# A change to a kernel

A Trainium2 kernel in raw Bass. Each change is traced through the code before it is run; then its result is given, and at the end why.

## The inputs

From the reference program:

~~~python
D_MODEL = 1024
BATCH = 1
SEQ = 1024
DEPTH = 1
N_MIXERS = 4
EPS = 1e-6
CONV_WIDTH = 31
HGRN_EXPAND = 128
HGRN_HEADS = D_MODEL // HGRN_EXPAND
HGRN_CHUNK = 64
POOL_WINDOWS = (2, 4, 8, 16)
POOL_GROUPS = len(POOL_WINDOWS)
POOL_DIM = D_MODEL // POOL_GROUPS
SB_HEADS = 16
SB_HEAD_DIM = D_MODEL // SB_HEADS
SB_BLOCK = 128
MOE_GROUPS = 4
MOE_EXPERTS_PER_GROUP = 8
MOE_EXPERTS = MOE_GROUPS * MOE_EXPERTS_PER_GROUP
MOE_TOP_K = 2
MOE_HIDDEN = D_MODEL // 2
MOE_BLOCK = 128
ATT_HEADS = 8
ATT_KV_HEADS = 2
ATT_HEAD_DIM = 128
ATT_GROUP = ATT_HEADS // ATT_KV_HEADS
ROPE_THETA = 500000.0
ROPE_FRACTION = 4
IDX_HEADS = 4
IDX_DIM = 64
TOPK_MAX = 256
Q_BLOCK = 128
SSM_EXPAND = 2
SSM_D_INNER = SSM_EXPAND * D_MODEL
SSM_HEAD_DIM = 64
SSM_HEADS = SSM_D_INNER // SSM_HEAD_DIM
SSM_GROUPS = 4
SSM_STATE = 128
SSM_CONV = 4
SSM_CHUNK = 128
N_BRANCHES = 2
ATT_Q_DIM = ATT_HEADS * ATT_HEAD_DIM
ATT_KV_DIM = ATT_KV_HEADS * ATT_HEAD_DIM
IDX_ROT_DIM = IDX_DIM // ROPE_FRACTION
def setup_inputs(seed=0):
    out = dict(first_inputs(seed))
    for name, value in second_inputs(seed + 1).items():
        if name != "x":
            out[name + "_2"] = value
    return out
def setup_inputs(seed=0):
    import zlib
    import numpy as np
    out = dict(_drawn_inputs(seed))
    spreads = {}
    factors = {'ada_b': 2.866,
     'norm_mix_g': 4.386,
     'norm_ffn_g': 2.873,
     'conv_b_in': 8.0,
     'conv_b_dw': 7.505,
     'conv_ln_g': 4.34,
     'conv_ln_b': 8.0,
     'moe_b_rg': 8.0,
     'moe_b_re': 8.0,
     'ada_b_2': 8.0,
     'q_norm_g_2': 8.0,
     'k_norm_g_2': 8.0,
     'idx_k_ln_g_2': 8.0,
     'idx_k_ln_b_2': 154.79,
     'conv_b_2': 8.0,
     'd_skip_2': 5.383,
     'ssm_norm_g_2': 3.398}
    for name, (base, spread) in spreads.items():
        noise = np.random.default_rng([zlib.crc32(name.encode()), seed]).standard_normal(out[name].shape)
        drawn = base * np.exp(spread * noise) if base else spread * noise
        out[name] = jnp.asarray(drawn.astype(out[name].dtype))
    for name, factor in factors.items():
        out[name] = (out[name] * factor).astype(out[name].dtype)
    return out
~~~

## The kernel

This version passes the check below. Parts that the changes do not touch are left out, as marked.

~~~python
import numpy as np
from contextlib import ExitStack
import concourse.bass as bass
from concourse import mybir
F32 = mybir.dt.float32
I32 = mybir.dt.int32
U32 = mybir.dt.uint32
BF16 = mybir.dt.bfloat16
F16 = mybir.dt.float16
ALU = mybir.AluOpType
ACT = mybir.ActivationFunctionType
AX = mybir.AxisListType
P = 128
D = 1024
S = 1024
KC = D // P
TT = S // P
HALF = 512
EPS = 1e-6
CONV = 31
GROUPS, PER_GROUP = 4, 8
EXPERTS = GROUPS * PER_GROUP
FFN = D // 2
SLOT_BLOCKS = 2 * S // P + EXPERTS
HEADS, KV_HEADS, HD = 8, 2, 128
IDX_HEADS, IDX_DIM = 4, 64
TOPK = 256
SSM_INNER, SSM_HEADS, SSM_HD, SSM_GROUPS, SSM_N, SSM_CONV = 2048, 32, 64, 4, 128, 4
HPG = SSM_HEADS // SSM_GROUPS
GW = HPG * SSM_HD
BIG = 1.0e30
W_UP = 256.0
# ... lines 33 to 37 left out
PV_AT, PV_N = {}, 0
# ... lines 39 to 54 left out
def zero_fill(k, eng, zeros, done):
    first, parts = 2 * S // P, 4
    n = (SLOT_BLOCKS - first) // parts
    for i in range(parts):
        a = (first + i * n) * P
        eng.dma_start(k.slot_out[a:a + n * P, :].rearrange("(b p) d -> p b d", p=P),
                      zeros.unsqueeze(1).to_broadcast([P, n, D])).then_inc(done, 16)
    return 16 * parts
class Core:
    def __init__(self, nc, ctx, ins):
        self.nc, self.ctx, self.ins, self.sems = nc, ctx, ins, []
    def sb(self, name, shape, dtype=F32, ctx=None):
        return (ctx or self.ctx).enter_context(self.nc.sbuf_tensor(name, shape, dtype))
    def ps(self, name, shape, dtype=F32, ctx=None):
        return (ctx or self.ctx).enter_context(self.nc.psum_tensor(name, shape, dtype))
    def sem(self, name):
        self.sems.append(self.nc.alloc_semaphore(name))
        return self.sems[-1]
# ... lines 73 to 78 left out
    def pv(self, name, i=0, n=1):
        at = PV_AT[name] + i
        return self.params[:, at:at + n]
def chain(eng, sem):
    count = [0]
    def step(ins):
        count[0] += 1
        ins.then_inc(sem, 1)
        eng.wait_ge(sem, count[0])
    return step
def product(nc, out, lhsT, rhs, start, stop):
    (lh, ll), (rh, rl) = lhsT, rhs
# ... lines 91 to 95 left out
def modulation_stage(k):
# ... lines 97 to 100 left out
    with ExitStack() as ctx:
# ... lines 102 to 108 left out
        dve_step = k.sem("mod_dve_step")
# ... lines 110 to 120 left out
        def _(act):
# ... lines 122 to 126 left out
            nc.scalar.activation(csilu[:, 1, :], k.pv("c_2", 0, KC), ACT.Silu).then_inc(c_ready, 1)
        @block.vector
        def _(dve):
            step = chain(dve, dve_step)
            dve.wait_ge(c_ready, 1)
            for j in range(n1 + n2):
# ... lines 133 to 135 left out
                for c in range(KC):
                    src, scale = ring[:, j % slots, c, :], csilu[:, int(j >= n1), c:c + 1]
# ... lines 138 to 166 left out
def norm_transpose_stage(k, name, src, gain, shift, normed_dram=None, raw_dram=None):
    nc = k.nc
    with ExitStack() as ctx:
# ... lines 170 to 176 left out
        dve_step, stored = k.sem(f"{name}_dve_step"), k.sem(f"{name}_stored")
        block = ctx.enter_context(nc.Block())
        groups = KC * 2
        def at(g):
            return g // 2, slice(g % 2 * HALF, (g % 2 + 1) * HALF)
        @block.scalar
        def _(act):
            for t in range(TT):
                nc.scalar.activation(normed[:, t, :], src[:, t, :], ACT.Square,
                                     accum_out=ss[:, t:t + 1]).then_inc(squared, 1)
            act.wait_ge(var_ready, 1)
            nc.scalar.activation(ss[:, :], ss[:, :], ACT.Sqrt).then_inc(std_ready, 1)
            for g in range(groups):
                act.wait_ge(full_out, g + 1)
                c, span = at(g)
                nc.scalar.copy(k.hT[:, 0, c, span], full[:, g % 4]).then_inc(high_out, 1)
        @block.vector
        def _(dve):
# ... lines 195 to 202 left out
            for g in range(groups):
                dve.wait_ge(transposed, g + 1)
                c, span = at(g)
# ... lines 206 to 211 left out
        def _(pool):
            for g in range(groups):
                c, span = at(g)
# ... lines 215 to 230 left out
        if normed_dram is not None:
            @block.sync
            def _(sp):
                for t in range(TT):
                    sp.wait_ge(normed_ready, t + 1)
                    sp.dma_start(normed_dram[t * P:(t + 1) * P, :], normed[:, t, :]).then_inc(stored, 16)
                sp.wait_ge(stored, 16 * TT)
        if raw_dram is not None:
            @block.sync
            def _(sp):
                sp.dma_start(raw_dram.rearrange("(t p) d -> p t d", p=P), src[:, :, :]).then_inc(stored, 16)
                sp.wait_ge(stored, 16)
def high_part(nc, out, w):
    return nc.scalar.activation(out, w, ACT.Copy, scale=W_UP)
def low_part(nc, out, w, high):
    return nc.vector.scalar_tensor_tensor(out, in0=w, scalar=W_UP, in1=high, op0=ALU.mult, op1=ALU.subtract)
def conv_stage(k):
    nc, ins = k.nc, k.ins
    pad = CONV - 1
    with ExitStack() as ctx:
# ... lines 251 to 254 left out
        sig = k.sb("csig", [P, 2, S], ctx=ctx)
        pool_sum = k.sb("cpool_sum", [P, S], ctx=ctx)
        tap = k.sb("ctap", [P, 2, S], ctx=ctx)
        acc = [[k.ps(f"c{n}{i}", [P, S], ctx=ctx) for i in range(2)] for n in "ag"]
        w_in = [k.sem(f"cw_in{i}") for i in range(2)]
        mm_done, sig_done, u_done, conv_done = k.sem("c_mm"), k.sem("c_sig"), k.sem("c_u"), k.sem("c_conv")
        pads, tap_done, tap_added, dve_step = k.sem("c_pads"), k.sem("c_tap"), k.sem("c_tap_added"), k.sem("c_dve")
# ... lines 262 to 290 left out
        def _(act):
# ... lines 292 to 297 left out
            for i in range(KC):
# ... lines 299 to 303 left out
                nc.scalar.activation(sig[:, i % 2], acc[1][i % 2][:, :], ACT.Sigmoid, scale=1.0 / W_UP,
                                     bias=k.pv("conv_b_in", KC + i)).then_inc(sig_done, 1)
                act.wait_ge(u_done, i + 1)
                for j in range(pool_taps):
# ... lines 308 to 310 left out
                    nc.scalar.activation(tap[:, n % 2], u[:, i % 2, j:j + S], ACT.Copy,
                                         scale=w_down[:, i * CONV + j:i * CONV + j + 1]).then_inc(tap_done, 1)
# ... lines 313 to 328 left out
        def _(dve):
# ... lines 330 to 332 left out
            nc.vector.tensor_scalar(b_up[:, :], k.pv("conv_b_in", 0, KC), W_UP, None, ALU.mult).then_inc(pads, 1)
# ... lines 334 to 342 left out
            for i in range(KC):
# ... lines 344 to 348 left out
                nc.vector.scalar_tensor_tensor(
                    u[:, i % 2, pad:pad + S], in0=acc[0][i % 2][:, :], scalar=b_up[:, i:i + 1],
                    in1=sig[:, i % 2], op0=ALU.add, op1=ALU.mult).then_inc(u_done, 1)
# ... lines 352 to 362 left out
def conv_norm_stage(k):
    nc, ins = k.nc, k.ins
    with ExitStack() as ctx:
# ... lines 366 to 369 left out
        var_sb, std_done, scaled, activated, high, dve_step = (
# ... lines 371 to 408 left out
        def _(act):
# ... lines 410 to 417 left out
            for n, (h, c) in enumerate(pieces):
                act.wait_ge(scaled, n + 1)
                nc.scalar.activation(y(h, c), y(h, c), ACT.Silu, bias=k.pv("conv_ln_b", c),
                                     scale=k.pv("conv_ln_g", c)).then_inc(activated, 1)
# ... lines 422 to 426 left out
def token_projection_stage(k, name, actT, gate_cols, out_dram=None, x_from=None):
    nc, w = k.nc, k.next_w
    with ExitStack() as ctx:
        ws = k.sb(f"{name}_ws", [P, 2, KC, D], F16, ctx=ctx)
        gate = k.sb(f"{name}_gate", [P, D], ctx=ctx)
        gated = k.sb(f"{name}_gated", [P, 2, D], ctx=ctx)
        gate_ps = k.ps(f"{name}_gate_ps", [P, D], ctx=ctx)
        acc = [k.ps(f"{name}_ps{i}", [P, D], ctx=ctx) for i in range(3)]
        gate_mm, gate_sb, high, low = (k.sem(f"{name}_{n}") for n in ("gate_mm", "gate_sb", "high", "low"))
        mm_done, gated_done, added, stored = (k.sem(f"{name}_{n}") for n in ("mm", "gated_done", "added", "stored"))
# ... lines 437 to 439 left out
        def _(sp):
            if x_from is not None:
                sp.dma_start(k.x_tok[:, :, :], x_from.rearrange("(t p) d -> p t d", p=P)).then_inc(x_in, 16)
            if out_dram is not None:
                for t in range(TT):
                    sp.wait_ge(added, t + 1)
                    sp.dma_start(out_dram[t * P:(t + 1) * P, :], k.x_tok[:, t, :]).then_inc(stored, 16)
                sp.wait_ge(stored, 16 * TT)
# ... lines 448 to 473 left out
        def _(act):
# ... lines 475 to 478 left out
            nc.scalar.activation(gate[:, :], gate_ps[:, :], ACT.Copy, scale=1.0 / W_UP).then_inc(gate_sb, 1)
# ... lines 480 to 499 left out
def router_stage(k):
    nc, ins = k.nc, k.ins
    NL = GROUPS + EXPERTS
    with ExitStack() as ctx:
        sb = lambda n, s, d=F32: k.sb(f"r_{n}", s, d, ctx=ctx)
# ... lines 505 to 508 left out
        oh1, oh2, mask = sb("oh1", [P, TT, EXPERTS]), sb("oh2", [P, TT, EXPERTS]), sb("mask", [P, TT, EXPERTS])
        goh, gex = sb("goh", [P, TT, GROUPS]), sb("gex", [P, TT, GROUPS])
        c1, m1, m2, e2, gp = (sb(n, [P, TT]) for n in ("c1", "m1", "m2", "e2", "gp"))
        cnt, nb, cum, start, one = (sb(n, [P, EXPERTS]) for n in ("cnt", "nb", "cum", "start", "one"))
# ... lines 513 to 524 left out
        mask_ready, pos_done, dest_ready, zero_sb, zeroed, scattered, tab_in, tab_done, dve_step = (
# ... lines 526 to 555 left out
                nc.tensor.matmul(pos_ps[:, t, :], lhsT=k.const("before"), rhs=mask[:, t, :],
                                 start=t == 0, stop=True)
# ... lines 558 to 573 left out
        def _(dve):
# ... lines 575 to 608 left out
            v.tensor_tensor(mask[:, :, :], oh1[:, :, :], oh2[:, :, :], ALU.add).then_inc(mask_ready, 1)
# ... lines 610 to 651 left out
def experts_stage(k):
# ... lines 653 to 655 left out
    least = 2 * S // P // 2
    with ExitStack() as ctx:
        sb = lambda n, s, d=F32: k.sb(f"m_{n}", s, d, ctx=ctx)
# ... lines 659 to 667 left out
        g_in, u_in, d_in, x_in, y_stored = (two(n) for n in ("g_in", "u_in", "d_in", "x_in", "y_stored"))
# ... lines 669 to 673 left out
        def count(eng):
            return eng.value_load(k.pairs[0:1, 0:1], min_val=least - 3, max_val=SLOT_BLOCKS // 2 - 3) + 3
        @block.sync
        def _(sp):
            pairs = count(sp)
            def load(v, b, first):
# ... lines 680 to 683 left out
                sp.dma_start(wg[:, b], ins["moe_w_gate"][bass.ds(e, 1)].rearrange("e (c p) n -> p (e c) n", p=P)) \
                    .then_inc(g_in[b], 16)
# ... lines 686 to 719 left out
        def _(pe):
# ... lines 721 to 727 left out
            def G(n, b, r, first=False):
                pe.wait_ge(xt_sb, n + 1)
                pe.wait_ge(g_in[b], 16 * r + 16)
# ... lines 731 to 790 left out
        def _(act):
            pairs = count(act)
            def silu(n, first=False):
# ... lines 794 to 796 left out
                nc.scalar.activation(sg[:, :], g_ps[:, :], ACT.Silu).then_inc(sg_done, 1)
# ... lines 798 to 875 left out
def combine_stage(k):
    nc, ins = k.nc, k.ins
    with ExitStack() as ctx:
        sb = lambda n, s, d=F32: k.sb(f"b_{n}", s, d, ctx=ctx)
# ... lines 880 to 884 left out
        gate_mm, gate_sb, f_in, summed, added, squared, var, std, dve_step = (k.sem(f"b_{n}") for n in (
# ... lines 886 to 915 left out
        def _(act):
            act.wait_ge(gate_mm, 1)
            nc.scalar.copy(gate[:, :], gate_ps[:, :]).then_inc(gate_sb, 1)
            for t in range(TT):
# ... lines 920 to 922 left out
                nc.scalar.activation(sq[:, t % 2], k.x_tok[:, t, :], ACT.Square,
                                     accum_out=ss[:, t:t + 1]).then_inc(squared, 1)
# ... lines 925 to 927 left out
        def _(dve):
            step = chain(dve, dve_step)
# ... lines 930 to 950 left out
def alloc_routing(k, ctx):
# ... lines 952 to 954 left out
    k.block_expert = k.sb("block_expert", [P, SLOT_BLOCKS], I32, ctx=ctx)
    k.pairs = k.sb("pairs", [P, 1], I32, ctx=ctx)
    k.normed_dram = k.nc.dram_tensor("normed_tokens", (S, D), F32, kind="Internal").ap()
    k.table_dram = k.nc.dram_tensor("slot_table", (SLOT_BLOCKS * P, 1), F32, kind="Internal").ap()
    k.slot_out = k.nc.dram_tensor("slot_out", (SLOT_BLOCKS * P, D), F32, kind="Internal").ap()
QK_HEADS = HEADS + KV_HEADS
TOKEN_COLS = 1536 + 356
ROPE_A, ROPE_I = HD // 4 // 2, IDX_DIM // 4 // 2
def qkv_stage(k):
# ... lines 964 to 970 stand in the diff
        lnr = sb("lnr", [P, 2, IDX_DIM])
        pos_i, pos = sb("pos_i", [P, TT], I32), sb("pos", [P, TT])
        nf = ROPE_A + ROPE_I
        freq, ang, turns = sb("freq", [P, nf]), sb("ang", [P, TT, nf]), sb("turns", [P, TT, nf])
        sin, cos = sb("sin", [P, TT, nf]), sb("cos", [P, TT, nf])
        ss, mu = sb("ss", [P, 2, QK_HEADS + 1]), sb("mu", [P, 2])
# ... lines 977 to 984 left out
        sq_done, var, std, scaled, gained, ready, ang_ready, trig, dve_step, pool_step = (k.sem(f"q_{n}") for n in (
            "sq_done", "var", "std", "scaled", "gained", "ready", "ang_ready", "trig", "dve_step", "pool_step"))
# ... lines 987 to 1003 left out
        def _(pe):
# ... lines 1005 to 1016 left out
            for t in range(TT):
                for n, (a, b) in enumerate(spans):
                    w_n = w_q[:, :, :, a:b] if n < 2 else w_rest[:, :, :, a - S:b - S]
                    if t:
                        pe.wait_ge(raw_done, 5 * (t - 1) + evac[n])
                    for c in range(KC):
# ... lines 1023 to 1025 left out
                        last = product(nc, mm[n][:, 0:b - a], part(k.hT, c, slice(t * P, (t + 1) * P)),
# ... lines 1027 to 1032 left out
        def _(act):
            for c in range(KC):
                act.wait_ge(w_in[c % 2], 16 * (c // 2 + 1))
                high_part(nc, w_q[:, 0, c, :], raw[:, c % 2, 0:S])
                high_part(nc, w_rest[:, 0, c, 0:rest], raw[:, c % 2, S:TOKEN_COLS]).then_inc(high, 1)
# ... lines 1038 to 1040 left out
            def out(t):
                span = slice(t * P, (t + 1) * P)
# ... lines 1043 to 1056 left out
            for t in range(TT):
                if t >= 2:
                    act.wait_ge(tr_done, 4 * (t - 1))
                for n, (a, b) in enumerate(spans):
                    act.wait_ge(mm_done, 4 * t + n + 1)
                    if n == 2:
                        nc.scalar.activation(raw[:, t % 2, a:a + 256], mm[n][:, 0:256], ACT.Copy,
                                             scale=1.0 / W_UP).then_inc(raw_done, 1)
                        nc.scalar.activation(k.v_tok[:, t, :], mm[n][:, 256:512], ACT.Copy,
                                             scale=1.0 / W_UP).then_inc(raw_done, 1)
                    else:
                        nc.scalar.activation(raw[:, t % 2, a:b], mm[n][:, 0:b - a], ACT.Copy,
                                             scale=1.0 / W_UP).then_inc(raw_done, 1)
# ... lines 1070 to 1090 left out
        def _(dve):
            step = chain(dve, dve_step)
            v = nc.vector
            for c in range(KC):
                dve.wait_ge(high, c + 1)
                low_part(nc, w_q[:, 1, c, :], raw[:, c % 2, 0:S], w_q[:, 0, c, :])
                low_part(nc, w_rest[:, 1, c, 0:rest], raw[:, c % 2, S:TOKEN_COLS],
                         w_rest[:, 0, c, 0:rest]).then_inc(low, 1)
# ... lines 1099 to 1102 left out
            step(v.tensor_scalar(turns[:, :, :], ang[:, :, :], float(1 / (2 * np.pi)), None, ALU.mult))
# ... lines 1104 to 1106 left out
            c2 = float(np.float32(np.round((2 * np.pi - c1) * 2 ** 21) / 2 ** 21))
            for part in (c1, c2, 2 * np.pi - c1 - c2):
                step(v.scalar_tensor_tensor(ang[:, :, :].rearrange("p t f -> p (t f)"),
                                            in0=turns[:, :, :].rearrange("p t f -> p (t f)"), scalar=float(-part),
# ... lines 1111 to 1116 left out
            v.tensor_scalar(cos[:, :, :], cos[:, :, :], -1.0, float(np.pi / 2), ALU.mult, ALU.add).then_inc(ang_ready, 1)
            dve.wait_ge(trig, 1)
            def rope(x, heads, half, at, t):
                cs = cos[:, t, at:at + half].unsqueeze(1).to_broadcast([P, heads, half])
                sn = sin[:, t, at:at + half].unsqueeze(1).to_broadcast([P, heads, half])
# ... lines 1122 to 1129 left out
            for t in range(TT):
# ... lines 1131 to 1136 left out
                step(v.tensor_scalar(k.widx[:, t, :], r[:, 1856:1860], float(IDX_HEADS ** -0.5 * IDX_DIM ** -0.5),
# ... lines 1138 to 1156 left out
                rope(qi, IDX_HEADS, ROPE_I, ROPE_A, t)
                if t >= 2:
                    dve.wait_ge(tr_done, 4 * (t - 1))
                step(v.tensor_copy(kd[:, s], kc_[:, s].unsqueeze(1).to_broadcast([P, 2, IDX_DIM])))
                dve.wait_ge(gained, 2 * t + 2)
                rope(heads, QK_HEADS, ROPE_A, 0, t)
                dve.sem_inc(ready, 1)
def causal(b):
    n = (b + 1) * P
    return n, b * (b + 1) // 2 * P
# ... lines 1167 to 1195 stand in the diff
                n, _ = causal(b)
                for h in range(IDX_HEADS):
                    m = i * IDX_HEADS + h
                    if m >= 2:
                        pe.wait_ge(relu, m - 1)
                    rows = slice(IDX_DIM * (h % 2), IDX_DIM * (h % 2 + 1))
# ... lines 1202 to 1205 left out
                    last.then_inc(sc_done, 1)
                for j in share[i]:
                    pe.wait_ge(high, j + 1)
                    pe.wait_ge(low, j + 1)
                    if j >= 2:
                        pe.wait_ge(pj_out, j - 1)
                    for a in range(0, S, HALF):
                        for c in range(KC):
                            last = product(nc, pj_ps[j % 2][:, a:a + HALF], part(ws, j % 2, c),
                                           part(k.hT, c, slice(a, a + HALF)), c == 0, c == KC - 1)
                    last.then_inc(pj_done, 1)
        @block.scalar
        def _(act):
            def split(j):
                act.wait_ge(w_in[j % 2], 16 * (j // 2 + 1))
                high_part(nc, w[:, j % 2], w[:, j % 2]).then_inc(scaled, 1)
                if j >= 2:
                    act.wait_ge(pj_done, j - 1)
                act.wait_ge(scaled, j + 1)
                nc.scalar.copy(ws[:, 0, j % 2], w[:, j % 2]).then_inc(high, 1)
            split(0)
            for i, b in enumerate(blocks):
                n, _ = causal(b)
# ... lines 1229 to 1246 stand in the diff
                pool.wait_ge(high, j + 1)
                nc.gpsimd.tensor_tensor(ws[:, 1, j % 2], w[:, j % 2], ws[:, 0, j % 2], ALU.subtract) \
                    .then_inc(low, 1)
# ... lines 1250 to 1272 stand in the diff
            step = chain(dve, dve_step)
            v = nc.vector
            dve.wait_ge(fut, 1)
            for b in range(first):
                n, at = causal(b)
# ... lines 1278 to 1292 stand in the diff
    with ExitStack() as ctx:
        sb = lambda n, s, d=F32: k.sb(f"a_{n}", s, d, ctx=ctx)
        sm, pT = sb("sm", [P, 2, S]), sb("pT", [P, 2, S])
        mx, nb, rs = sb("mx", [P, 2]), sb("nb", [P, 2]), sb("rs", [P, 2])
        s_ps = [k.ps(f"a_s{i}", [P, S], ctx=ctx) for i in range(2)]
        t_ps = k.ps("a_t", [P, S], ctx=ctx)
        o_ps = [k.ps(f"a_o{i}", [P, P], ctx=ctx) for i in range(2)]
        s_done, masked, neg, exped, scaled, t_done, t_out, o_done, o_out, dve_step = (k.sem(f"a_{n}") for n in (
            "s_done", "masked", "neg", "exped", "scaled", "t_done", "t_out", "o_done", "o_out", "dve_step"))
        jobs = [(b, h) for b in range(TT) for h in range(HEADS)]
        block = ctx.enter_context(nc.Block())
        @block.tensor
        def _(pe):
            def scores(m):
                b, h = jobs[m]
                n, _ = causal(b)
                if m >= 2:
                    pe.wait_ge(masked, m - 1)
                for a in range(0, n, HALF):
                    e = min(n, a + HALF)
                    last = nc.tensor.matmul(s_ps[m % 2][:, a:e], lhsT=k.qT[:, h, b * P:(b + 1) * P],
                                            rhs=k.kT[:, h // (HEADS // KV_HEADS), a:e], start=True, stop=True)
                last.then_inc(s_done, 1)
            def transposes(m):
                b, h = jobs[m]
# ... lines 1318 to 1324 left out
            def values(m):
                b, h = jobs[m]
# ... lines 1327 to 1334 left out
            for m in range(-2, len(jobs)):
                if m + 2 < len(jobs):
                    scores(m + 2)
                if 0 <= m + 1 < len(jobs):
# ... lines 1339 to 1342 left out
        def _(act):
            def exps(m):
                n, _ = causal(jobs[m][0])
                act.wait_ge(neg, m + 1)
                nc.scalar.activation(sm[:, m % 2, 0:n], sm[:, m % 2, 0:n], ACT.Exp, bias=nb[:, m % 2:m % 2 + 1],
                                     scale=scale, accum_out=rs[:, m % 2:m % 2 + 1]).then_inc(exped, 1)
            for m in range(-2, len(jobs)):
                if 0 <= m + 1 < len(jobs):
                    n, _ = causal(jobs[m + 1][0])
# ... lines 1352 to 1355 left out
                if m + 2 < len(jobs):
                    exps(m + 2)
        @block.vector
        def _(dve):
            step = chain(dve, dve_step)
            v = nc.vector
            def out(m):
                b, h = jobs[m]
                dve.wait_ge(o_done, m + 1)
                z = k.z_att[:, h, b * P:(b + 1) * P]
                nc.vector.tensor_tensor(z, o_ps[m % 2][:, :], z, ALU.mult).then_inc(o_out, 1)
            def mask(m):
                n, at = causal(jobs[m][0])
# ... lines 1369 to 1372 left out
                v.tensor_tensor_reduce(out=sm[:, s, 0:n], in0=s_ps[s][:, 0:n], in1=k.bias[:, at:at + n], scale=1.0,
                                       scalar=-3.0e38, op0=ALU.add, op1=ALU.max,
                                       accum_out=mx[:, s:s + 1]).then_inc(masked, 1)
                dve.wait_ge(masked, m + 1)
                v.tensor_scalar(nb[:, s:s + 1], mx[:, s:s + 1], -scale, None, ALU.mult).then_inc(neg, 1)
            def normalise(m):
                n, _ = causal(jobs[m][0])
# ... lines 1380 to 1383 left out
            for m in range(-2, len(jobs)):
                if 0 <= m + 1 < len(jobs):
                    normalise(m + 1)
                if m + 2 < len(jobs):
                    mask(m + 2)
                if m >= 0:
                    out(m)
def branch_att_stage(k):
    nc, ins = k.nc, k.ins
    with ExitStack() as ctx:
# ... lines 1394 to 1399 stand in the diff
        stored = k.sem("ba_stored")
        block = ctx.enter_context(nc.Block())
        @block.sync
        def _(sp):
            for j in range(KC):
                if j >= 2:
# ... lines 1406 to 1414 stand in the diff
            for j in range(KC):
                pe.wait_ge(high, j + 1)
                pe.wait_ge(low, j + 1)
                if j >= 2:
                    pe.wait_ge(out, j - 1)
                for c in range(KC):
# ... lines 1421 to 1423 left out
                    for a in range(0, S, HALF):
                        last = product(nc, acc[j % 2][:, a:a + HALF], part(ws, j % 2, c),
                                       part(oT, c, slice(a, a + HALF)), c == 0, c == KC - 1)
                last.then_inc(done, 1)
        @block.scalar
        def _(act):
            def split(j):
                act.wait_ge(w_in[j % 2], 16 * (j // 2 + 1))
                if j >= 2:
                    act.wait_ge(done, j - 1)
                high_part(nc, ws[:, 0, j % 2], w[:, j % 2]).then_inc(high, 1)
            nc.scalar.copy(oT[:, 0, 0, :], k.z_att[:, 0, :]).then_inc(o_high, 1)
            split(0)
            for c in range(1, KC):
                nc.scalar.copy(oT[:, 0, c, :], k.z_att[:, c, :]).then_inc(o_high, 1)
# ... lines 1439 to 1441 left out
        def _(dve):
# ... lines 1443 to 1446 left out
            for c in range(KC):
                dve.wait_ge(o_high, c + 1)
                nc.vector.tensor_tensor(oT[:, 1, c, :], k.z_att[:, c, :], oT[:, 0, c, :], ALU.subtract).then_inc(o_low, 1)
                if c == 0:
                    split(0)
            for j in range(KC):
# ... lines 1453 to 1460 stand in the diff
        sb = lambda n, s=(P, TT, SSM_HEADS), d=F32: k.sb(f"d_{n}", list(s), d, ctx=ctx)
        rows = sb("rows", (P, 2, SSM_HEADS))
        x, u, w1, lnw, eq = sb("x"), sb("u"), sb("w1"), sb("lnw"), sb("eq")
        sums = [k.ps(f"d_ps{i}", [P, TT, SSM_HEADS], ctx=ctx) for i in range(3)]
        r_in, a_done, absx, exped, plus, logged, adt_ready, summed, expsum, dve_step = (k.sem(f"d_{n}") for n in (
            "r_in", "a_done", "absx", "exped", "plus", "logged", "adt_ready", "summed", "expsum", "dve_step"))
# ... lines 1467 to 1473 left out
        def _(act):
# ... lines 1475 to 1481 left out
            for src, dst in zip(sums, (k.e_cum, k.e_after, k.e_all)):
                last = nc.scalar.activation(dst[:, :, :], src[:, :, :], ACT.Exp)
            last.then_inc(expsum, 1)
        @block.tensor
        def _(pe):
            pe.wait_ge(adt_ready, 1)
            for n, tri in enumerate(("upto", "after", "ones")):
# ... lines 1489 to 1492 left out
        def _(dve):
            step = chain(dve, dve_step)
# ... lines 1495 to 1505 left out
            step(v.tensor_scalar(eq[:, :, :], w1[:, :, :], 0.0, None, ALU.is_equal))
# ... lines 1507 to 1519 left out
def ssm_inputs_stage(k, g):
# ... lines 1521 to 1523 left out
    with ExitStack() as ctx:
        sb = lambda n, s, d=F32: k.sb(f"i{g}_{n}", s, d, ctx=ctx)
# ... lines 1526 to 1531 left out
        pads, pj_done, u_done, conv, act_done, tr_done, tr_out, dve_step, high, low = (
            k.sem(f"i{g}_{n}") for n in ("pads", "pj_done", "u_done", "conv", "act_done", "tr_done",
# ... lines 1534 to 1555 left out
        def _(pe):
# ... lines 1557 to 1565 left out
            for j in range(6):
# ... lines 1567 to 1574 left out
                last.then_inc(pj_done, 1)
# ... lines 1576 to 1617 left out
        def _(act):
            def split(j):
                act.wait_ge(w_in[j % 2], 16 * (j // 2 + 1))
                if j >= 2:
                    act.wait_ge(pj_done, j - 1)
                high_part(nc, ws[:, 0, j % 2], w[:, j % 2]).then_inc(high, 1)
            def activate(j):
                act.wait_ge(conv, j + 1)
                nc.scalar.activation(dsts[j], dsts[j], ACT.Silu, bias=k.pv("conv_b_2", tiles[j])).then_inc(act_done, 1)
            def out(j):
                for h in range(2):
                    act.wait_ge(tr_done, 2 * j + h + 1)
                    dst = k.x_ssm[:, 4 * h:4 * h + 4, j * P:(j + 1) * P] if j < 4 else k.B_tok[:, 4 * h:4 * h + 4, :]
                    nc.scalar.copy(dst, tr[h][:, :].rearrange("p (t q) -> p t q", q=P)).then_inc(tr_out, 1)
            split(0)
            for j in range(6):
# ... lines 1634 to 1638 left out
                act.wait_ge(pj_done, j + 1)
                if j >= 2:
                    act.wait_ge(conv, j - 1)
                nc.scalar.activation(u[:, j % 2, pad:pad + S], pj[j % 2][:, :], ACT.Copy,
                                     scale=1.0 / W_UP).then_inc(u_done, 1)
# ... lines 1644 to 1649 left out
            for t in range(TT):
                act.wait_ge(z_done, t + 1)
                nc.scalar.activation(k.z_ssm[:, t, :], z_ps[t % 2][:, :], ACT.Silu, scale=1.0 / W_UP).then_inc(z_out, 1)
def ssm_scan_stage(k, g):
    nc, ins = k.nc, k.ins
    heads = slice(g * HPG, (g + 1) * HPG)
    with ExitStack() as ctx:
        sb = lambda n, s, d=F32: k.sb(f"y{g}_{n}", s, d, ctx=ctx)
# ... lines 1658 to 1675 left out
        jobs = [(m, a) for a in (0, HALF) for m in range(KC)]
# ... lines 1677 to 1682 left out
        def accumulate(dve, j):
            m, a = jobs[j]
            dst = k.y_ssm[:, m, a:a + HALF]
            dve.wait_ge(q["br_done"], j + 1)
            if g == 0:
                nc.vector.tensor_scalar(dst, bank(j), 1.0 / W_UP, None, ALU.mult).then_inc(q["br_out"], 1)
# ... lines 1689 to 1711 left out
        def _(pe):
            def segments(t):
                span = slice(t * P, (t + 1) * P)
# ... lines 1715 to 1750 left out
            for t in range(TT + 2):
                s = t % 2
                span = slice(t * P, (t + 1) * P)
# ... lines 1754 to 1779 left out
        def _(act):
# ... lines 1781 to 1787 left out
            for t in range(TT + 2):
                if t + 1 < TT:
                    decay(t + 1)
                if 1 <= t <= TT:
                    act.wait_ge(q["gated"], t)
                    nc.scalar.activation(sq[:, :], k.z_ssm[:, t - 1, :], ACT.Square,
                                         accum_out=ss[:, t - 1:t]).then_inc(q["squared"], 1)
                    act.wait_ge(q["squared"], t)
                    nc.scalar.activation(ss[:, t - 1:t], ss[:, t - 1:t], ACT.Sqrt, bias=eps[:, :],
                                         scale=1.0 / GW).then_inc(q["std"], 1)
# ... lines 1798 to 1801 left out
                if t < 4:
                    if t == 0:
                        act.wait_ge(k.w_branch_in, 16)
                    nc.scalar.activation(ws[:, 0, t], w[:, t], ACT.Copy, scale=gain[:, t:t + 1]).then_inc(q["w_high"], 1)
        @block.vector
        def _(dve):
# ... lines 1808 to 1810 left out
            v.tensor_scalar(gain[:, :], k.pv("ssm_norm_g_2", 4 * g, 4), W_UP, None, ALU.mult).then_inc(q["small"], 1)
            dve.wait_ge(q["small"], 2)
            for t in range(TT + 2):
                s = t % 2
                if t < TT:
# ... lines 1816 to 1845 left out
                    v.tensor_tensor(z, z, y[:, :], ALU.mult).then_inc(q["gated"], 1)
                    dve.wait_ge(q["gated"], t + 1)
# ... lines 1848 to 1866 left out
def merge_stage(k):
    nc, ins = k.nc, k.ins
    with ExitStack() as ctx:
        w = k.sb("mg_w", [P, 2, KC, P], ctx=ctx)
        ws = k.sb("mg_ws", [P, 2, 2, KC, P], F16, ctx=ctx)
        sig, att = k.sb("mg_sig", [P, 2, S], ctx=ctx), k.sb("mg_att", [P, KC, S], ctx=ctx)
        att_in = [k.sem(f"mg_att_in{j}") for j in range(KC)]
        acc = [k.ps(f"mg_ps{i}", [P, S], ctx=ctx) for i in range(2)]
        w_in = [k.sem(f"mg_w_in{i}") for i in range(2)]
        done, out, mul, added, high, low, m_high, m_low = (k.sem(f"mg_{n}") for n in (
# ... lines 1877 to 1879 left out
        def _(sp):
            for j in range(KC):
# ... lines 1882 to 1885 left out
                sp.dma_start(att[:, j, :], k.att_dram[j]).then_inc(att_in[j], 16)
# ... lines 1887 to 1889 left out
        def _(pe):
            for j in range(KC):
# ... lines 1892 to 1895 left out
                for a in range(0, S, HALF):
                    for c in range(KC):
                        last = product(nc, acc[j % 2][:, a:a + HALF], part(ws, j % 2, c),
                                       part(k.hT, c, slice(a, a + HALF)), c == 0, c == KC - 1)
                last.then_inc(done, 1)
        @block.scalar
        def _(act):
            def split(j):
                act.wait_ge(w_in[j % 2], 16 * (j // 2 + 1))
                if j >= 2:
                    act.wait_ge(done, j - 1)
                high_part(nc, ws[:, 0, j % 2], w[:, j % 2]).then_inc(high, 1)
            split(0)
            for j in range(KC):
                if j + 1 < KC:
                    split(j + 1)
                act.wait_ge(done, j + 1)
                if j >= 2:
                    act.wait_ge(added, j - 1)
                nc.scalar.activation(sig[:, j % 2], acc[j % 2][:, :], ACT.Sigmoid, scale=1.0 / W_UP).then_inc(out, 1)
                act.wait_ge(added, j + 1)
                nc.scalar.copy(k.merged[:, 0, j, :], att[:, j, :]).then_inc(m_high, 1)
        @block.vector
        def _(dve):
# ... lines 1920 to 1924 left out
            for j in range(KC):
# ... lines 1926 to 1928 left out
                nc.vector.tensor_tensor(sig[:, j % 2], sig[:, j % 2], k.y_ssm[:, j, :], ALU.mult).then_inc(mul, 1)
                dve.wait_ge(mul, j + 1)
                dve.wait_ge(att_in[j], 16)
                nc.vector.tensor_tensor(att[:, j, :], att[:, j, :], sig[:, j % 2], ALU.add).then_inc(added, 1)
                dve.wait_ge(m_high, j + 1)
                nc.vector.tensor_tensor(k.merged[:, 1, j, :], att[:, j, :], k.merged[:, 0, j, :], ALU.subtract)
def mixer_program(nc, ins, out):
    with ExitStack() as ctx:
# ... lines 1937 to 1940 left out
        k.att_dram = nc.dram_tensor("gated_att", (KC, P, S), F32, kind="Internal").ap()
        k.hT = k.sb("hT", [P, 2, KC, S], F16)
        with ExitStack() as first:
            k.x_tok = k.sb("x_tok", [P, TT, D], ctx=first)
            alloc_routing(k, first)
            modulation_stage(k)
            with ExitStack() as c:
# ... lines 1948 to 1958 left out
            combine_stage(k)
            norm_transpose_stage(k, "two", k.x_tok, k.gain[:, 2 * KC:3 * KC], k.mod[:, 6 * KC:7 * KC],
                                 raw_dram=k.x_dram)
        k.clear_semaphores()
        second_block(k, out)
def second_block(k, out):
# ... lines 1965 to 1978 stand in the diff
    k.clear_semaphores()
    with ExitStack() as s:
        k.y_ssm = k.sb("y_ssm", [P, KC, S], ctx=s)
        with ExitStack() as grp:
            k.dt, k.adt, k.e_cum, k.e_after, k.e_all = (
                k.sb(n, [P, TT, SSM_HEADS], ctx=grp) for n in ("dt", "adt", "e_cum", "e_after", "e_all"))
# ... lines 1985 to 1989 left out
            k.w_group, k.ws_group = k.sb("w_group", [P, KC, GW], ctx=grp), k.sb("ws_group", [P, 2, KC, GW], F16, ctx=grp)
            k.yT = k.sb("yT", [P, 2, 4, S], F16, ctx=grp)
# ... lines 1992 to 1996 left out
        k.merged = k.sb("merged", [P, 2, KC, S], F16, ctx=s)
# ... lines 1998 to 2047 left out
~~~

## The check

Each version is built for the chip and then run in the instruction-level simulator with its race detector on. The run must end, and the outputs must be finite and agree with the reference within bounds. A version can fail by a data race, a semaphore race, a deadlock, NaN or inf, wrong values, a read of memory that it has not written, or a refusal by the build. The simulator fills memory that was never written with NaN and refuses most reads of bytes that still belong to an earlier tile.

## Change 1, to the kernel above

~~~diff
--- before.py
+++ after.py
@@ -964,7 +964,7 @@
     nc, ins = k.nc, k.ins
     with ExitStack() as ctx:
         sb = lambda n, s, d=F32: k.sb(f"q_{n}", s, d, ctx=ctx)
-        w_q, w_rest = (x[:, :, :].bitcast(F16).rearrange("p c (s n) -> p s c n", s=2) for x in (k.g_att, k.z_att))
+        w_q, w_rest = (x[:, :, :].bitcast(F16).rearrange("p c (s n) -> p s c n", s=2) for x in (k.ws_q, k.z_att))
         raw = sb("raw", [P, 2, TOKEN_COLS])
         sq = sb("sq", [P, QK_HEADS * HD])
         gq = sb("gq", [P, 2, HD])
@@ -1167,29 +1167,41 @@
 def select_stage(k):
     nc, ins = k.nc, k.ins
     first = TOPK // P
-    NEVER = -3.0e38
     with ExitStack() as ctx:
         sb = lambda n, s, d=F32: k.sb(f"s_{n}", s, d, ctx=ctx)
         w, scaled = sb("w", [P, 2, KC, P]), k.sem("s_scaled")
         ws = sb("ws", [P, 2, 2, KC, P], F16)
         high, low = k.sem("s_high"), k.sem("s_low")
-        rl, work, best = sb("rl", [P, 2, S]), sb("work", [P, 2, S]), sb("best", [P, 2, 8])
+        blocks = list(range(first, TT))
+        work_at = [sum(P * (b + 1) for b in blocks[:i]) for i in range(len(blocks) + 1)]
+        rl, work, sig = sb("rl", [P, 2, S]), sb("work", [P, work_at[-1]]), sb("sig", [P, 2, S])
+        mask, ties, rank = sb("mask", [P, S], BF16), sb("ties", [P, S]), sb("rank", [P, S])
+        found, cand, kept = (sb(n, [P, len(blocks)], I32) for n in ("found", "cand", "kept"))
+        count, room = sb("count", [P, len(blocks)]), sb("room", [P, len(blocks)])
         future = sb("future", [P, P])
         sc_ps = [k.ps(f"s_sc{i}", [P, S], ctx=ctx) for i in range(2)]
         pj_ps = [k.ps(f"s_pj{i}", [P, S], ctx=ctx) for i in range(2)]
         w_in = [k.sem(f"s_w_in{i}") for i in range(2)]
-        pj_done, pj_out, sc_done, relu, used, scored, picked, fut, dve_step, pool_step = (k.sem(f"s_{n}") for n in (
-            "pj_done", "pj_out", "sc_done", "relu", "used", "scored", "picked", "fut", "dve_step", "pool_step"))
-        blocks = list(range(first, TT))
-        jobs = [(dst, func, n) for dst, func in ((k.z_att, ACT.Silu), (k.g_att, ACT.Sigmoid)) for n in range(KC)]
-        share = [range(16 * i // len(blocks), 16 * (i + 1) // len(blocks)) for i in range(len(blocks))]
+        pj_done, pj_out, sc_done, relu, used, scored, counted, fut, dve_step = (k.sem(f"s_{n}") for n in (
+            "pj_done", "pj_out", "sc_done", "relu", "used", "scored", "counted", "fut", "dve_step"))
+        stored, relu_sb = [k.sem(f"s_stored{n}") for n in range(2)], k.sem("s_relu_sb")
+        groups = [range(0, 1), range(1, 3), range(3, 6)]
+        share = [range(2 * KC * i // len(blocks), 2 * KC * (i + 1) // len(blocks)) for i in range(len(blocks))]
         block = ctx.enter_context(nc.Block())
         @block.sync
         def _(sp):
-            for j in range(len(jobs)):
+            for j in range(2 * KC):
                 if j >= 2:
                     sp.wait_ge(low, j - 1)
                 sp.dma_start(w[:, j % 2], ins["w_gates"][j]).then_inc(w_in[j % 2], 16)
+                if j >= KC + 2:
+                    sp.wait_ge(pj_out, j - 1)
+                    sp.dma_start(k.att_dram[j - KC - 2], sig[:, j % 2]).then_inc(stored[j % 2], 16)
+            for j in range(2 * KC, 2 * KC + 2):
+                sp.wait_ge(pj_out, j - 1)
+                sp.dma_start(k.att_dram[j - KC - 2], sig[:, j % 2]).then_inc(stored[j % 2], 16)
+            for n in range(2):
+                sp.wait_ge(stored[n], 16 * KC // 2)
         @block.tensor
         def _(pe):
             for i, b in enumerate(blocks):
@@ -1229,18 +1241,23 @@
                 for h in range(IDX_HEADS):
                     m = i * IDX_HEADS + h
                     act.wait_ge(sc_done, m + 1)
-                    if m >= 2:
-                        act.wait_ge(used, m - 1)
+                    if m >= 2 and (m - 2) % IDX_HEADS:
+                        act.wait_ge(used, m - 2 - (m - 2) // IDX_HEADS)
                     nc.scalar.activation(rl[:, m % 2, 0:n], sc_ps[m % 2][:, 0:n], ACT.Relu).then_inc(relu, 1)
+                    act.wait_ge(relu, m + 1)
+                    dst = work[:, work_at[i]:work_at[i + 1]] if h == 0 else rl[:, m % 2, 0:n]
+                    nc.scalar.activation(dst, rl[:, m % 2, 0:n], ACT.Copy,
+                                         scale=k.widx[:, b, h:h + 1]).then_inc(relu_sb, 1)
                 for j in share[i]:
-                    dst, func, n_ = jobs[j]
-                    if j + 1 < len(jobs):
+                    if j + 1 < 2 * KC:
                         split(j + 1)
                     act.wait_ge(pj_done, j + 1)
-                    nc.scalar.activation(dst[:, n_, :], pj_ps[j % 2][:, :], func, scale=1.0 / W_UP).then_inc(pj_out, 1)
+                    if j >= KC + 2:
+                        act.wait_ge(stored[j % 2], 16 * ((j - KC) // 2))
+                    dst, func = (k.z_att[:, j, :], ACT.Silu) if j < KC else (sig[:, j % 2], ACT.Sigmoid)
+                    nc.scalar.activation(dst, pj_ps[j % 2][:, :], func, scale=1.0 / W_UP).then_inc(pj_out, 1)
         @block.gpsimd
         def _(pool):
-            step = chain(pool, pool_step)
             nc.gpsimd.tensor_scalar(future[:, :], k.const("before"), -BIG, None, ALU.mult).then_inc(fut, 1)
             pool.wait_ge(fut, 1)
             def split(j):
@@ -1250,23 +1267,15 @@
             split(0)
             for i, b in enumerate(blocks):
                 n, _ = causal(b)
-                wk = work[:, i % 2, 0:n]
-                if i >= 2:
-                    pool.wait_ge(picked, i - 1)
-                for h in range(IDX_HEADS):
+                wk = work[:, work_at[i]:work_at[i + 1]]
+                for h in range(1, IDX_HEADS):
                     m = i * IDX_HEADS + h
-                    pool.wait_ge(relu, m + 1)
-                    r = rl[:, m % 2, 0:n]
-                    if h == 0:
-                        nc.gpsimd.tensor_scalar(wk, r, k.widx[:, b, h:h + 1], None, ALU.mult).then_inc(used, 1)
-                    else:
-                        step(nc.gpsimd.tensor_scalar(r, r, k.widx[:, b, h:h + 1], None, ALU.mult))
-                        nc.gpsimd.tensor_tensor(wk, wk, r, ALU.add).then_inc(used, 1)
-                    pool.wait_ge(used, m + 1)
-                nc.gpsimd.tensor_tensor(work[:, i % 2, b * P:n], work[:, i % 2, b * P:n], future[:, :],
-                                        ALU.add).then_inc(scored, 1)
+                    pool.wait_ge(relu_sb, m + 1)
+                    nc.gpsimd.tensor_tensor(wk, wk, rl[:, m % 2, 0:n], ALU.add).then_inc(used, 1)
+                    pool.wait_ge(used, m - i)
+                nc.gpsimd.tensor_tensor(wk[:, b * P:n], wk[:, b * P:n], future[:, :], ALU.add).then_inc(scored, 1)
                 for j in share[i]:
-                    if j + 1 < len(jobs):
+                    if j + 1 < 2 * KC:
                         split(j + 1)
         @block.vector
         def _(dve):
@@ -1278,15 +1287,39 @@
                 if b:
                     v.memset(k.bias[:, at:at + b * P], 0.0)
                 v.tensor_copy(k.bias[:, at + b * P:at + n], future[:, :])
-            for i, b in enumerate(blocks):
-                n, at = causal(b)
-                wk = work[:, i % 2, 0:n]
-                dve.wait_ge(scored, i + 1)
-                for r in range(TOPK // 8):
-                    step(v.max(best[:, r % 2], wk))
-                    step(v.match_replace(wk, best[:, r % 2], wk, NEVER))
-                v.tensor_scalar(k.bias[:, at:at + n], wk, NEVER / 2, -BIG, ALU.is_gt, ALU.mult).then_inc(picked, 1)
-            dve.wait_ge(picked, len(blocks))
+            scores = lambda i: work[:, work_at[i]:work_at[i + 1]]
+            def counts(group, threshold, op):
+                for i in group:
+                    v.tensor_scalar(mask[:, 0:P * (blocks[i] + 1)], scores(i), threshold(i), 0.0, op, ALU.add,
+                                    accum_out=count[:, i:i + 1]).then_inc(counted, 1)
+                    done[0] += 1
+                dve.wait_ge(counted, done[0])
+            done = [0]
+            for group in groups:
+                span = slice(group[0], group[-1] + 1)
+                f, c, kp, cnt = found[:, span], cand[:, span], kept[:, span], count[:, span]
+                dve.wait_ge(scored, group[-1] + 1)
+                counts(group, lambda i: 0.0, ALU.is_ge)
+                step(v.tensor_scalar(f, cnt, TOPK - 0.5, -1.0, ALU.is_lt, ALU.mult))
+                step(v.tensor_scalar(c, f, 1 << 30, None, ALU.bitwise_xor))
+                for bit in range(30, -1, -1):
+                    counts(group, lambda i: cand[:, i:i + 1].bitcast(F32), ALU.is_ge)
+                    step(v.tensor_scalar(kp, cnt, TOPK - 0.5, float(1 << bit), ALU.is_ge, ALU.mult))
+                    if bit:
+                        v.scalar_tensor_tensor(c, in0=kp, scalar=1 << (bit - 1), in1=f, op0=ALU.bitwise_xor,
+                                               op1=ALU.bitwise_xor)
+                    step(v.tensor_tensor(f, f, kp, ALU.bitwise_xor))
+                least = lambda i: found[:, i:i + 1].bitcast(F32)
+                counts(group, least, ALU.is_gt)
+                step(v.tensor_scalar(room[:, span], cnt, -1.0, float(TOPK), ALU.mult, ALU.add))
+                for i in group:
+                    n, at = causal(blocks[i])
+                    e, r = ties[:, 0:n], rank[:, 0:n]
+                    step(v.tensor_scalar(e, scores(i), least(i), None, ALU.is_equal))
+                    step(v.tensor_tensor_scan(r, e, e, 0.0, ALU.add, ALU.max))
+                    step(v.scalar_tensor_tensor(e, in0=r, scalar=room[:, i:i + 1], in1=e, op0=ALU.is_le, op1=ALU.mult))
+                    step(v.scalar_tensor_tensor(e, in0=scores(i), scalar=least(i), in1=e, op0=ALU.is_gt, op1=ALU.add))
+                    step(v.tensor_scalar(k.bias[:, at:at + n], e, -1.0, BIG, ALU.add, ALU.mult))
 def attention_stage(k):
     nc = k.nc
     scale = float(HD ** -0.5)
@@ -1394,6 +1427,7 @@
         w = k.sb("ba_w", [P, 2, KC, P], ctx=ctx)
         ws = k.sb("ba_ws", [P, 2, 2, KC, P], F16, ctx=ctx)
         oT = k.sb("ba_o", [P, 2, KC, S], F16, ctx=ctx)
+        gated, g_in = k.sb("ba_gated", [P, KC, S], ctx=ctx), k.sem("ba_g_in")
         acc = [k.ps(f"ba_ps{i}", [P, S], ctx=ctx) for i in range(2)]
         w_in = [k.sem(f"ba_w_in{i}") for i in range(2)]
         done, out, high, low, o_high, o_low = (k.sem(f"ba_{n}") for n in ("done", "out", "high", "low", "o_high", "o_low"))
@@ -1406,9 +1440,11 @@
                     sp.wait_ge(high, j - 1)
                     sp.wait_ge(low, j - 1)
                 sp.dma_start(w[:, j % 2], ins["w_branch_att"][j]).then_inc(w_in[j % 2], 16)
+                if j == 1:
+                    sp.dma_start(gated[:, :, :], k.att_dram.rearrange("c p s -> p c s")).then_inc(g_in, 16)
             for j in range(KC):
                 sp.wait_ge(out, j + 1)
-                sp.dma_start(k.att_dram[j], k.g_att[:, j, :]).then_inc(stored, 16)
+                sp.dma_start(k.att_dram[j], gated[:, j, :]).then_inc(stored, 16)
             sp.wait_ge(stored, 16 * KC)
         @block.tensor
         def _(pe):
@@ -1453,8 +1489,9 @@
                 if j + 1 < KC:
                     split(j + 1)
                 dve.wait_ge(done, j + 1)
-                nc.vector.scalar_tensor_tensor(k.g_att[:, j, :], in0=acc[j % 2][:, :], scalar=1.0 / W_UP,
-                                               in1=k.g_att[:, j, :], op0=ALU.mult, op1=ALU.mult).then_inc(out, 1)
+                dve.wait_ge(g_in, 16)
+                nc.vector.scalar_tensor_tensor(gated[:, j, :], in0=acc[j % 2][:, :], scalar=1.0 / W_UP,
+                                               in1=gated[:, j, :], op0=ALU.mult, op1=ALU.mult).then_inc(out, 1)
 def step_sizes_stage(k):
     nc, ins = k.nc, k.ins
     with ExitStack() as ctx:
@@ -1965,14 +2002,15 @@
     ctx = k.ctx
     k.dt_raw, k.widx = k.sb("dt_raw", [P, TT, SSM_HEADS]), k.sb("widx", [P, TT, IDX_HEADS])
     with ExitStack() as att:
-        k.g_att = k.sb("g_att", [P, KC, S], ctx=att)
         k.z_att = k.sb("z_att", [P, KC, S], ctx=att)
         k.qT, k.kT = k.sb("qT", [P, HEADS, S], ctx=att), k.sb("kT", [P, KV_HEADS, S], ctx=att)
         k.v_tok = k.sb("v_tok", [P, TT, KV_HEADS * HD], ctx=att)
         k.bias = k.sb("bias", [P, TT * (TT + 1) // 2 * P], BF16, ctx=att)
         with ExitStack() as idx:
             k.qidxT, k.kidxT = k.sb("qidxT", [P, 2, S], ctx=idx), k.sb("kidxT", [P, S], ctx=idx)
-            qkv_stage(k)
+            with ExitStack() as q_weights:
+                k.ws_q = k.sb("ws_q", [P, KC, S], ctx=q_weights)
+                qkv_stage(k)
             select_stage(k)
         attention_stage(k)
         branch_att_stage(k)
~~~

### Trace

1. Hunks in order.
 - qkv: `w_q` becomes a view of `k.ws_q`, not `k.g_att`.
 - select, declarations: `work` becomes one region per block; `sig`, `mask`, `ties`, `rank`, `found`, `cand`, `kept`, `count`, `room` are added; `best`, `picked`, `pool_step` go; `counted`, `stored[2]`, `relu_sb` come.
 - select, sync: gate jobs 8..15 are stored from `sig` to `att_dram`.
 - select, scalar: the head weight is applied here by an extra Copy; new `used` arithmetic and `stored` waits.
 - select, gpsimd: only adds remain in the loop over the heads.
 - select, vector: max/match_replace becomes a bitwise threshold search.
 - branch_att: `gated` is loaded from `att_dram`, multiplied and stored back.
 - second_block: `g_att` is removed; `ws_q` lives only during qkv.

2. Space, KiB per partition in select. Common, among others: hT 32, dt_raw 1, widx 0.125, z_att 32, qT 32, kT 8, v_tok 8, bias 9, qidxT 8, kidxT 4. Before, in addition: g_att 32, w 8, ws 8, rl 8, work 8, future 0.5, best 0.06, so about 64.6. After: w 8, ws 8, rl 8, work 128*33*4 B = 16.5, sig 8, mask 2, ties 4, rank 4, future 0.5, plus five tiny tensors, so about 59.1. The stage shrinks. In qkv `ws_q` has the size `g_att` had, and in branch_att `gated` does. PSUM is unchanged at 8 banks. Space closes.

3. `ws_q` is [P, 8, 1024] fp32, so the F16 view and rearrange have the old shape. It is written by `high_part(nc, w_q[:, 0, c, :], ...)` and `low_part`, then read by PE inside qkv. Its release precedes select, which has no use of it. No printed line still names `g_att`; left-out lines cannot be checked for it.

4. Scalar relu path. Is `used` counted correctly? The pool increments it for h=1,2,3 only, so after add (i, h) it holds 3i+h = m-i. ACT at m waits `m - 2 - (m - 2) // IDX_HEADS`. At m=3, the previous user of slot 1 is m=1 and the wait is 1: the first add. At m=4: slot 0, user m=2, wait 2. At m=5: user m=3, wait 3. At m=6 the user is m=4 (h=0) and no wait is made. At m=23: user 21 (i=5, h=1), wait 16 = 15+1. All match.
 The skipped case: rl[0] of m=4 was read only by ACT's own Copy into `work`. Before Relu 6, ACT passes `act.wait_ge(relu, m + 1)` for m=5, and Relu 5 was queued behind that Copy. The Trainium skill's PSUM page gives ScalarE a strict FIFO queue, so the read precedes the overwrite.

5. Copy in place: it reads rl after `act.wait_ge(relu, m + 1)`, which covers the same-engine read after write. PE frees `sc_ps` on `relu`, and only Relu reads that bank. For h=0 the Copy fills `work[:, work_at[i]:work_at[i + 1]]`, width n. The pool at h=1 waits `relu_sb` 4i+2, which includes h=0's increment. Each next add waits `used` m-i, so successive pool instructions are separated. No `work` region is reused, so dropping the `picked` wait leaves no unguarded overwrite.

6. `sig` and `att_dram`. SP at j=10 waits `pj_out` 9, so job 8 is finished, and stores sig[0] to att_dram[0]. ACT at job 10 waits `stored[0]` 16*(2//2)=16. Job 11 waits stored[1] 16; job 12 waits 32; job 15 waits stored[1] 16*3=48. The stores of jobs 9, 11, 13 give 48. The tail j=16, 17 waits 15 and 16 and stores indices 6 and 7. Each semaphore ends at 64 = `16 * KC // 2`. Can two stores share a semaphore in flight? Store of job 10 needs pj_out 11, whose activation waited stored[0] 16. They are serial, so the count is unambiguous.

7. Deadlock? ACT at job J needs load J+1, which SP reaches after iteration J's `pj_out` J-1: jobs up to J-2, already done. It also needs `low` J, which is pool split J-1, run in an earlier pool share and fed by earlier `high` and `relu_sb`. The store ACT awaits at job J (of job J-2) needs pj_out J-1, behind SP's wait for `low` J-1. DVE feeds nobody. J=8, 10 and 15 were all walked this way; no cycle.

8. Search arithmetic. `f` is -1 where fewer than 256 scores are >= 0, else 0; -0.0 casts to 0. Positive row: c=0x40000000, and each kept bit is set by xor. Inf (0x7F800000) is never kept because finite scores give count 0. Negative row: f=0xFFFFFFFF, c=0xBFFFFFFF; a kept bit is cleared, shrinking the magnitude while at least 256 remain. Could a NaN threshold survive? At bit 23, if no exponent bit was cleared, c=0xFF7FFFFF = -FLT_MAX, and every score including -1e30 counts: 384 or more. It is cleared. The last bit 0 skips the next candidate correctly. `float(1 << bit)` is a power of two, exact through the cast. The skill's page on scalar operands says bit-vector immediates are raw patterns and xor is exact; the integer `1 << 30` fits that if the builder encodes it as integer, which cannot be seen.

9. Ties: `room` = 256 minus count strictly above. The scan with add then max of e with itself is a running count, r = max(state+e, e). `r <= room` keeps the earliest ties, and adding `x > T` gives 1 for exactly 256 keys. Bias is (e-1)*BIG: 0 or -1e30. Row 256 of block 2 has 257 causal keys, so future keys lose.

10. DVE ordering. `count` is read after `dve.wait_ge(counted, done[0])`; the first group contributes 33, and the total is 198. The candidate op carries no increment, while the next op rewrites `f`, which it reads. Is that a race? It is a write after read in one queue, which the vector page does not treat; that page's warned hazard is read after write. The later read of `cand` follows a wait on the subsequent `f` op, which completes behind it in the FIFO. Passing code signals similarly for the pair of `low_part` calls. `mask` is rewritten within a group but never read. Adjacent writes to it are in queue order; the skill does not state how a detector treats them, so a little risk stays.

11. Operands: pointer scalars are fp32 [P,1] columns, one per instruction; all inputs are SBUF at partition 0; `accum_out` is fp32, and counts up to 1024 are exact. `mask` in BF16 holds 0/1 only.

12. branch_att: select waits both `stored` totals before its block ends. The `gated` load signals `g_in`, DVE waits 16 before multiplying, and each store back follows `out`, hence follows the load. The in-place element operation matches the old one on `g_att`.

13. Weighing: no printed line yields a fault. The riskiest new access is the reuse of `rl` without a `used` wait after h=0, closed by the ACT FIFO and `act.wait_ge(relu, m + 1)`. Remaining doubt sits on integer immediates and on unsignalled DVE neighbours. The forecast is a pass.

Verdict before the run: it passes the check (chance of passing: 75 in 100).

### Result

The version failed with a data race.

~~~text
RaceCondition: Single-core race (core 0)
WRITE(s_mask) without proper synchronization with prior op WRITE(s_mask) which is DVE instruction #1380, but this WRITE is only synchronized with DVE instructions through #1379.
Prior Instruction I-8547 : DVE TensorScalarPtr wait:S[s_scored]>=3 out=[dt.bfloat16@s_mask_set:[[1024, 128], [1, 512]], dt.float32@s_count_set+1:[[6, 128], [1, 1]]] in=[dt.float32@s_work_set+384:[[4224, 128], [1, 512]], 0, 0] op0=AluOpType.is_ge reverse0=False op1=AluOpType.add reverse1=False apply_transpose=False is_tensor_scalar_addr=False is_scalar_tensor_tensor=False is_tensor_tensor_scan=False negate_second_output=False  update:S[s_counted]++1
Current Instruction I-8548 : DVE TensorScalarPtr out=[dt.bfloat16@s_mask_set:[[1024, 128], [1, 640]], dt.float32@s_count_set+2:[[6, 128], [1, 1]]] in=[dt.float32@s_work_set+896:[[4224, 128], [1, 640]], 0, 0] op0=AluOpType.is_ge reverse0=False op1=AluOpType.add reverse1=False apply_transpose=False is_tensor_scalar_addr=False is_scalar_tensor_tensor=False is_tensor_tensor_scan=False negate_second_output=False  update:S[s_counted]++1
~~~

## Trying a fix

The message sets two writes of `s_mask` against each other. I-8547, Vector instruction #1380, writes 512 columns and `count` column 1: `i` = 1 in `range(1, 3)`. I-8548 writes 640 columns and `count` column 2: `i` = 2. Both start at column 0, so 512 columns overlap, while the later write is ordered only through #1379. The change put `dve.wait_ge(counted, done[0])` after the loop in `counts`; step 10 noticed these adjacent writes but trusted queue order. Group `range(0, 1)` has no pair; `range(3, 6)` repeats the slip. A repair can make each write wait for the previous one's completion. Moving the wait into the loop covers every call and group without separate mask regions.

~~~diff
--- before.py
+++ after.py
@@ -1294,5 +1294,5 @@
                                     accum_out=count[:, i:i + 1]).then_inc(counted, 1)
                     done[0] += 1
-                dve.wait_ge(counted, done[0])
+                    dve.wait_ge(counted, done[0])
             done = [0]
             for group in groups:
~~~

Each `counts` instruction increments `counted` once, and the wait for that total now precedes the next write of `mask`. The total stays 198, no space is added, and the wait needs only an instruction already issued, so no deadlock arises. The search's unsignalled candidate write remains; group 0 precedes the reported pair and contains it without a report. Later value errors could still have been hidden, but a pass is likely. Chance of passing: 87 in 100.

The patched version passed the check.

The pass confirms that ordering the `mask` writes ends the report and that nothing later in the check fails; the patched version was not run on a chip. The patch cures the fault: within a group all the writes start at column 0, so each pair needs the order it now has. It gives up issuing a group's passes back to back. Separate `mask` regions, declared beside `ties` and `rank`, were another place to mend.

## Why change 1 failed

The deciding rule is the message's: a Vector write that overlaps an earlier Vector write needs a wait that covers that write, or an explicit drain, and queue order does not count. Before the change `step` waited after every `v.max` and `v.match_replace`.

A chip would lose nothing by this pair: no printed line reads `mask`, and the counts go to separate columns, so the order of the two dead writes cannot reach an output.

The trace in hindsight. Step 10 reached the place and left it at "Adjacent writes to it are in queue order" and "a little risk stays". It took comfort from `mask` never being read. Its comparison with the `low_part` pair was drawn for the `cand` operation and is true, but it lends `mask` no support, because those two write different buffers, `w_q` and `w_rest`.

The printed code gave the warning: the new tie code keeps the removed loop's habit of wrapping each instruction in `step`. In the printed vector code of this stage, only `counts` writes one range twice without a wait.

Step 13's "no printed line yields a fault" is therefore false, and so is its choice of the `rl` reuse as the riskiest new access. Step 7's "run in an earlier pool share" does not hold for J=4, 7 and 12, where pool split J-1 stands in the same share; that share follows only adds already fed by ACT, so the finding of no cycle stands. The unsignalled `cand` operation that step 10 also questioned, and judged safe, stands unchanged in the patched version. Among the numbers that recount correctly are the 33 passes per member and the `used` waits.

To carry over. When several Vector instructions share a single wait at the end of a loop, check that every output, a discarded elementwise result included, goes to different bytes, or put a wait between the writes that overlap; this checker does not accept queue order between overlapping Vector writes. The rule is not to be carried to TensorE matmuls of one row tile: the printed accumulating matmuls write one PSUM range repeatedly, with one `last.then_inc(pj_done, 1)` after them, and pass.
